# A change to a kernel

A Trainium2 kernel in Tile. Each change is traced through the code before it is run; then its result is given, and at the end why.

## The inputs

From the reference program:

~~~python
D_MODEL = 1024
BATCH = 1
SEQ = 256
DEPTH = 2
N_META = 16
HG_HEADS = 8
HG_DK = 128
HG_DV = D_MODEL // HG_HEADS
HG_DIM_K = HG_HEADS * HG_DK
HG_DIM_V = HG_HEADS * HG_DV
CHUNK = 16
PAD_FRONT = (-N_META) % CHUNK
CONV_DIM = D_MODEL
CONV_WIDTH = 31
D_FF = 2816
N_EXPERTS = 8
TOP_K = 2
D_FF_EXPERT = 3584
N_DENSE = (DEPTH + 1) // 2
N_MOE = DEPTH // 2
DN_ALPHA = (2 * DEPTH) ** 0.25
DN_BETA = (8 * DEPTH) ** -0.25
LN_EPS = 1e-5
RMS_EPS = 1e-6
OFF_Q = 0
OFF_F = OFF_Q + HG_DIM_K
OFF_I = OFF_F + HG_DIM_K
OFF_OG = OFF_I + HG_DIM_V
OFF_CV = OFF_OG + HG_DIM_V
OFF_CG = OFF_CV + CONV_DIM
OFF_GA = OFF_CG + CONV_DIM
OFF_GB = OFF_GA + D_MODEL
IN_COLS = OFF_GB + D_MODEL
kernel_name = "hgrn2_conformer_gated_moe_deepnorm"
~~~

The reference program's inputs, by name, type and shape:

~~~text
x: float32 [1, 256, 1024]
meta_tokens: float32 [16, 1024]
ln_in_g: float32 [1024]
ln_in_b: float32 [1024]
w_in: float32 [2, 1024, 8192]
lower_bounds: float32 [2, 1024]
hg_norm_g: float32 [2, 1024]
w_hg_out: float32 [2, 1024, 1024]
conv_w: float32 [2, 31, 1024]
conv_b: float32 [2, 1024]
conv_ln_g: float32 [2, 1024]
conv_ln_b: float32 [2, 1024]
w_conv_out: float32 [2, 1024, 1024]
w_out: float32 [2, 1024, 1024]
ln1_g: float32 [2, 1024]
ln1_b: float32 [2, 1024]
ffn_w_gate: float32 [1, 1024, 2816]
ffn_w_up: float32 [1, 1024, 2816]
ffn_w_down: float32 [1, 2816, 1024]
moe_router: float32 [1, 1024, 8]
moe_w_gate: float32 [1, 8, 1024, 3584]
moe_w_up: float32 [1, 8, 1024, 3584]
moe_w_down: float32 [1, 8, 3584, 1024]
ln2_g: float32 [2, 1024]
ln2_b: float32 [2, 1024]
~~~

## The kernel

This version passes the check below. Parts that the changes do not touch are left out, as marked.

~~~python
from contextlib import ExitStack
import concourse.bass as bass
import concourse.tile as tile
from concourse import mybir
from concourse.masks import make_identity
F32 = mybir.dt.float32
F32R = mybir.dt.float32r
I32 = mybir.dt.int32
U8 = mybir.dt.uint8
AF = mybir.ActivationFunctionType
ALU = mybir.AluOpType
AX = mybir.AxisListType
PSUM = bass.MemoryType.PSUM
P = 128
D = 1024
KB = D // P
NM = 16
S = 256
T = NM + S
# ... lines 20 to 23 left out
NE = 8
FFE = 3584
# ... lines 26 to 29 left out
CW = 256
CAP = 128
VECS = ["ln_in_g", "ln_in_b", "lower_bounds", "hg_norm_g", "conv_b", "conv_ln_g", "conv_ln_b",
        "ln1_g", "ln1_b", "ln2_g", "ln2_b"]
def f32(ap):
    return ap.bitcast(F32)
# ... lines 36 to 58 left out
    def activation(self, out, in_, func, **k):
        need = self.SETS.get(func)
        if need and need != self.now:
            self.eng.preload_act_table_set(need)
            self.now = need
        return self.eng.activation(out, in_, func, **k)
class Trunk:
    def __init__(self, ctx, tc, I, out, dbg=None):
        self.ctx, self.tc, self.nc, self.I, self.out = ctx, tc, tc.nc, I, out
        self.dbg = dbg or {}
        pool = lambda name, bufs, **k: ctx.enter_context(tc.tile_pool(name=name, bufs=bufs, **k))
# ... lines 70 to 72 left out
        self.hs = pool("halves", 17)
        self.tp = pool("temps", 6)
        self.sp = pool("small", 2)
        self.dp = tc.tile_pool(name="mixer", bufs=1)
        self.mp = None
        self.ps = pool("psum", 3, space=PSUM)
# ... lines 79 to 81 left out
        self.stream, self.fill, self.pend = [], [], []
        self.t_pe = self.t_dve = 0.0
        self.V = Priced(self.nc.vector, self)
        self.A = Tables(self.nc.scalar)
    def name(self, s="t"):
        self.n += 1
        return f"{s}{self.n}"
    def half(self, n, dt=F32, nm="hs", k=4):
        return self.hs.tile([P, k, n], dt, tag="hs", name=self.name(nm))
    def wide(self, n):
        return self.hs.tile([P, 4, n], F32, tag="wide", name=self.name("wide"), bufs=2)
    def halves(self, n, dt=F32, nm="hs"):
        return Halves([self.half(n, dt, nm), self.half(n, dt, nm)])
    def tmp(self, shape, dt=F32):
        return self.tp.tile(shape, dt, tag="tmp", name=self.name("tmp"))
    def mm(self, shape=(P, 512)):
        return self.ps.tile(list(shape), F32, tag="mm", name=self.name("mm"))
    def ca(self, shape=(P, 512)):
        return self.pc.tile(list(shape), F32, tag="ca", name=self.name("ca"))
    def st(self, shape=(P, 512)):
        return self.pst.tile(list(shape), F32, tag="st", name=self.name("st"))
    def pump(self):
        if self.stream:
            try:
                next(self.stream[0])
            except StopIteration:
                self.stream.pop(0)
        self.t_dve = max(self.t_dve, self.t_pe - 6.0)
        while self.fill and self.t_dve < self.t_pe:
            try:
                next(self.fill[0])
            except StopIteration:
                self.fill.pop(0)
    def drain(self, fill=True):
        while self.stream:
            try:
                next(self.stream[0])
            except StopIteration:
                self.stream.pop(0)
        while fill and self.fill:
            try:
                next(self.fill[0])
            except StopIteration:
                self.fill.pop(0)
    def flush(self):
        pend, self.pend = self.pend, []
        for f in pend:
            f()
# ... lines 130 to 132 left out
    def dumph(self, name, hv, n, lo=None):
        if name in self.dbg:
            for i in range(2):
# ... lines 136 to 138 left out
                if lo is not None:
                    self.nc.vector.tensor_tensor(t, a, f32(lo.t[i]), op=ALU.add)
# ... lines 141 to 143 left out
    def split(self, hi, lo, src, eng=None):
        self.A.activation(hi, src, AF.Copy)
        (eng or self.V).tensor_tensor(lo, src, f32(hi), op=ALU.subtract)
    def plan(self):
        I = self.I
# ... lines 149 to 151 left out
        def layer(l):
            wi = I["w_in"][l]
            mat = {n: (wi, i * D) for i, n in enumerate(["Q", "F", "I", "OG", "CV", "CG", "GA", "GB"])}
            mat["CO"], mat["HO"], mat["WO"] = [(I[n][l], 0) for n in ("w_conv_out", "w_hg_out", "w_out")]
            for n, j in self.order:
                w, c = mat[n]
                u.append(cols(w, c + j * CW))
# ... lines 159 to 163 left out
        for j in range(FF // CW):
            u.append(cols(I["ffn_w_gate"][0], j * CW))
            u.append(cols(I["ffn_w_up"][0], j * CW))
        wd = I["ffn_w_down"][0]
        for c in range(4):
            for a, b in ((0, 8), (8, 16), (16, 22)):
                u.append(wd[a * P:b * P, c * CW:(c + 1) * CW].rearrange("(k p) n -> p k n", p=P))
# ... lines 171 to 175 left out
    def load_ahead(self, upto):
        while len(self.loaded) < min(upto, len(self.units)):
            src = self.units[len(self.loaded)]
            t = self.rawp.tile([P, 2048], F32, tag="raw", name=self.name("raw"))
            k, n = src.shape[1], src.shape[2]
            v = t[:, :k * n].rearrange("p (k n) -> p k n", k=k)
            self.nc.sync.dma_start(v, src)
            self.loaded.append((t, k, n))
    def prep(self, upto):
        while len(self.ready) < min(upto, len(self.units)):
# ... lines 186 to 189 left out
            hi = self.wp.tile([P, 2048], F32R, tag="whi", name=self.name("whi"))
# ... lines 191 to 193 left out
            self.ready.append([a[:, :m].rearrange("p (k n) -> p k n", k=k) for a in (hi, lo)])
# ... lines 195 to 202 left out
    def gemm(self, x, lo, n, evac, psums=None, start=True, stop=True, kmap=None, kouter=False):
        nc = self.nc
        whi, wlo = self.unit()
        k = whi.shape[1]
        kmap = kmap or list(range(k))
        ps = psums or [self.mm((P, n)) for _ in range(2)]
        its = [(i, c) for i in range(k) for c in range(2)] if kouter else [(i, c) for c in range(2) for i in range(k)]
        for j, (i, c) in enumerate(its):
            xh, xl = x[0].blk(kmap[i], lo, lo + n), x[1].blk(kmap[i], lo, lo + n)
            a = slice(c * P, (c + 1) * P)
            first, last = start and i == 0, stop and i == k - 1
            nc.tensor.matmul(ps[c], whi[:, i, a], xh, start=first, stop=False)
            nc.tensor.matmul(ps[c], whi[:, i, a], xl, start=False, stop=False)
            nc.tensor.matmul(ps[c], wlo[:, i, a], xh, start=False, stop=last)
            self.t_pe += 3 * n * 0.000427
            if j == k - 1:
                self.flush()
# ... lines 220 to 222 left out
        if evac:
            self.pend.append(lambda: evac(ps))
        return ps
    def consts(self):
        nc, cp, I = self.nc, self.cp, self.I
        self.ident = cp.tile([P, P], F32, name="ident")
        make_identity(nc, self.ident)
        self.ones = cp.tile([P, P], F32, name="ones")
        nc.vector.memset(self.ones, 1.0 / D)
# ... lines 232 to 236 left out
    def level_masks(self):
        nc, cp = self.nc, self.cp
        self.masks = {}
        for h in (0, 1, 2, 4, 8, 16, 32, 64):
            f = self.tmp([P, P])
            if h == 0:
                nc.vector.tensor_copy(f, self.ident)
# ... lines 244 to 255 left out
    def params(self):
        nc, cp, I = self.nc, self.cp, self.I
        rows = self.tmp([P, P])
# ... lines 259 to 273 left out
        pt = self.st()
        nc.tensor.transpose(pt[:, :P], rows, self.ident)
        self.cols = cp.tile([P, P], F32, name="cols")
        nc.vector.tensor_copy(self.cols, pt[:, :P])
        self.cw = []
        for l in range(2):
            a = I["conv_w"][l].rearrange("j (b p) -> (j b) p", p=P)
            t0, t1 = self.tmp([P, P]), self.tmp([P, P])
            nc.scalar.dma_start(t0, a[0:P])
            nc.scalar.dma_start(t1[:120], a[P:248])
            pt = self.st()
            nc.tensor.transpose(pt[:, 0:P], t0, self.ident)
            nc.tensor.transpose(pt[:, P:248], t1[:120], self.ident[:120, :120])
            c = cp.tile([P, TAPS, KB], F32, name=f"cw{l}")
            nc.vector.tensor_copy(c.rearrange("p j b -> p (j b)"), pt[:, :248])
            self.cw.append(c)
    def col(self, nm, b, l=0):
        i = self.colix[nm] + l * KB + b
        return self.cols[:, i:i + 1]
    def lower_bound(self):
# ... lines 294 to 303 left out
        v.tensor_tensor(s, e0, e1, op=ALU.add)
        v.reciprocal(s, s)
        v.tensor_tensor(p0, e0, s, op=ALU.mult)
        v.tensor_tensor(e1, e1, s, op=ALU.mult)
        v.tensor_tensor(lb, p0, e1, op=ALU.add)
# ... lines 309 to 311 left out
        v.tensor_tensor(z, lb, has, op=ALU.mult)
        v.tensor_scalar(m, has, -1.0, 1.0, op0=ALU.mult, op1=ALU.add)
        v.tensor_tensor(z, z, m, op=ALU.add)
        self.A.activation(z, z, AF.Ln)
        v.tensor_scalar(m, m, -1e30, None, op0=ALU.mult)
        v.tensor_tensor(c[:, 0, :], z, m, op=ALU.add)
        v.tensor_scalar(c[:, 1, :], lb, -1.0, 1.0, op0=ALU.mult, op1=ALU.add)
# ... lines 319 to 325 left out
    def tok_stats(self, t, k):
        nc = self.nc
        st = self.sp.tile([P, 2, 6], F32, tag="bst", name=self.name("bst"))
        for c in range(2):
            nc.vector.bn_stats(st[:k, c, :], t[:k, c * 512:(c + 1) * 512])
        mv = self.sp.tile([P, 2], F32, tag="bmv", name=self.name("bmv"))
        nc.vector.bn_aggr(mv[:k], st[:k].rearrange("p c s -> p (c s)"))
        return mv, self.rstd_col(mv, k)
    def load_tokens(self):
        nc, I = self.nc, self.I
        x, m = I["x"][0], I["meta_tokens"]
        self.xt = []
        for i, (a, k) in enumerate(((0, 128), (128, 128), (256, 16))):
            t = self.hs.tile([P, D], F32, tag="hs", name=self.name("xt"))
# ... lines 340 to 344 left out
            self.xt.append((t, a, k))
    def input_norm(self):
        nc = self.nc
        for t, a, k in self.xt:
            mv, r = self.tok_stats(t, k)
            nc.vector.tensor_scalar(t[:k], t[:k], mv[:k, 0:1], r[:k], op0=ALU.subtract, op1=ALU.mult)
        hi, lo = self.halves(T, F32R, "h_hi"), self.halves(T, F32R, "h_lo")
        for b in range(KB):
            pt = self.mm((P, T))
            for t, a, k in self.xt:
                nc.tensor.transpose(pt[:, a:a + k], t[:k, b * P:(b + 1) * P], self.ident[:k, :k])
            f = self.tmp([P, T])
            nc.vector.tensor_scalar(f, pt, self.col("ln_in_g", b), self.col("ln_in_b", b),
                                    op0=ALU.mult, op1=ALU.add)
            self.split(hi.blk(b), lo.blk(b), f)
        return hi, lo
    def norm_sums(self, s, r, first, eng=None):
        nc = self.nc
        s1, s2 = s
        if first:
            self.A.activation(s1, r, AF.Copy)
            self.A.activation(s2, r, AF.Square)
        else:
            q = self.tmp(list(r.shape))
            self.A.activation(q, r, AF.Square)
            eng = eng or self.V
            eng.tensor_tensor(s1, s1, r, op=ALU.add)
            eng.tensor_tensor(s2, s2, q, op=ALU.add)
    def new_sums(self, n):
        t = self.tp.tile([P, 2, n], F32, tag="sums", name=self.name("sums"), bufs=1)
        return t[:, 0, :], t[:, 1, :]
    def norm_stats(self, s, n):
        nc = self.nc
        mu, e2 = self.st((P, n)), self.st((P, n))
        nc.tensor.matmul(mu, self.ones, s[0], start=True, stop=True)
        nc.tensor.matmul(e2, self.ones, s[1], start=True, stop=True)
        v = self.tmp([P, n])
# ... lines 382 to 384 left out
        rs = self.tp.tile([P, n], F32, tag="rstd", name=self.name("rstd"), bufs=1)
        self.A.activation(v, v, AF.Ln, bias=self.eps[:, 0:1])
        self.A.activation(rs, v, AF.Exp, scale=-0.5)
        return mu, rs
    def normed(self, r, mu, rs):
        t = self.tmp(list(r.shape))
        self.V.tensor_tensor(t, r, mu, op=ALU.subtract)
        self.V.tensor_tensor(t, t, rs, op=ALU.mult)
        return t
    def post_norm(self, r, s, g, b):
# ... lines 395 to 397 left out
        for i in range(KB):
            t = self.normed(r.blk(i), mu, rs)
            f = self.tmp([P, T])
# ... lines 401 to 403 left out
    def residual(self, r, h, ps, i, s):
        t = self.tmp([P, T])
        self.V.scalar_tensor_tensor(t, f32(h[1].blk(i)), ALPHA, ps, op0=ALU.mult, op1=ALU.add)
        self.V.scalar_tensor_tensor(r.blk(i), f32(h[0].blk(i)), ALPHA, t, op0=ALU.mult, op1=ALU.add)
        self.norm_sums(s, r.blk(i), i == 0)
    def conv(self, l, u, ready, s, t0, n, out):
        nc = self.nc
        cw = self.cw[l]
        for j in range(4):
# ... lines 413 to 415 left out
            acc = [self.st((P, n)) for _ in range(2)]
            for tap in range(TAPS):
                for c in range(2):
                    b = 2 * j + c
                    src = u.blk(b, t0 + tap, t0 + tap + n)
                    w = cw[:, tap, b:b + 1]
                    if tap == 0:
                        self.V.tensor_scalar(acc[c], src, w, self.col("conv_b", b, l), op0=ALU.mult, op1=ALU.add)
                    else:
                        self.V.scalar_tensor_tensor(acc[c], src, w, acc[c], op0=ALU.mult, op1=ALU.add)
                yield
            for c in range(2):
                b = 2 * j + c
                y = u.blk(b, 0, n)
                self.A.activation(y, acc[c], AF.Copy)
# ... lines 431 to 435 left out
        for b in range(KB):
            t = self.normed(u.blk(b, 0, n), mu, rs)
            f = self.tmp([P, n])
# ... lines 439 to 441 left out
    def forget(self, l, ps, j, c, k):
        nc, V = self.nc, self.V
        e = self.tmp([P, 2, T])
        z = self.tmp([P, 2, T])
        for i in range(2):
            self.A.activation(e[:, i, :], ps[i], AF.Abs)
        self.A.activation(e, e, AF.Exp, scale=-1.0)
        self.A.activation(e, e, AF.Ln, bias=1.0)
        b0 = 2 * j % 4
        cc, kk = c[:, b0:b0 + 2, :], k[:, b0:b0 + 2, :]
        w = None
        if l == 1:
            w = self.tmp([P, 2, T])
# ... lines 455 to 459 left out
        self.A.activation(kk, z, AF.Exp)
        if l == 0:
            return
        e = self.tmp([P, 2, T])
        self.A.activation(e, w, AF.Abs)
        self.A.activation(e, e, AF.Exp, scale=-1.0)
        self.A.activation(e, e, AF.Ln, bias=1.0)
        for i in range(2):
            b = 2 * j + i
            V.tensor_scalar(kk[:, i, :], kk[:, i, :], self.omlb[:, b:b + 1], None, op0=ALU.mult)
        V.scalar_tensor_tensor(w, w, 0.0, e, op0=ALU.max, op1=ALU.add)
        V.tensor_tensor(cc, cc, w, op=ALU.add)
    def values(self, ps, j):
        nc = self.nc
        for i in range(2):
            self.A.activation(self.itmp[i][:, :T], ps[i], AF.Copy)
        def turn():
            for i in range(2):
                pt = self.ca()
                for a in range(3):
                    nc.tensor.transpose(pt[:, a * P:(a + 1) * P], self.itmp[i][:, a * P:(a + 1) * P], self.ident)
                self.A.activation(self.v[:, :, 2 * j + i, :], pt[:, :384].rearrange("p (a v) -> p a v", a=3), AF.Copy)
        self.pend.append(turn)
    def attention(self, hf, c, k, q):
# ... lines 484 to 486 left out
        kq = [self.half(T, nm="kq") for _ in range(2)]
        banks = {}
        def mm_level(lev, ks, qs, tail):
            b = banks[lev] = []
            for blk in range(2):
                p = self.ca((P, 4, P))
# ... lines 493 to 495 left out
                b.append(p)
            self.t_pe += 1.8
            if tail:
                p = self.ca((P, 4, NM))
                for i in range(4):
                    nc.tensor.matmul(p[:NM, i, :], ks[:, i, S:T], qs[:, i, S:T], start=True, stop=True)
                b.append(p)
                self.t_pe += 0.35
        def keep(lev, h):
            b = banks.pop(lev)
            m = self.masks[h]
            for p, dst in zip(b, (a0[:, :, 0:P], a1[:, :, 0:P])):
                V.copy_predicated(dst, m[:, None, :].to_broadcast([P, 4, P]), p)
            if len(b) == 3:
                V.copy_predicated(a2, m[:NM, None, :NM].to_broadcast([NM, 4, NM]), b[2][:NM])
        def level(lev, h):
# ... lines 512 to 519 left out
            (cl, cr), (kl, _), (_, qr), (tl, tr) = parts(c), parts(k), parts(q), parts(t)
            last = (cl[:, :, h - 1:h] if h <= 8 else cl[:, :, :, h - 1:h]).to_broadcast(list(cl.shape))
            def one():
                if h > 1:
                    V.tensor_tensor(tl, last, cl, op=ALU.subtract)
# ... lines 525 to 527 left out
                else:
                    self.A.activation(tl, kl, AF.Copy)
            def two():
                V.tensor_tensor(cr, cr, last, op=ALU.add)
                V.tensor_tensor(tr, tr, qr, op=ALU.mult)
                if h > 1:
                    V.tensor_tensor(tl, tl, kl, op=ALU.mult)
            return one, two, lambda: mm_level(lev, t, t, h <= 8), lambda: keep(lev, h)
        def join_128(lev):
            t = kq[lev % 2]
            last = c[:, :, P - 1:P].to_broadcast([P, 4, P])
            def one():
                V.tensor_tensor(t[:, :, :P], last, c[:, :, :P], op=ALU.subtract)
                self.A.activation(t[:, :, P:T], c[:, :, P:T], AF.Exp)
                self.A.activation(t[:, :, :P], t[:, :, :P], AF.Exp)
            def two():
                V.tensor_tensor(c[:, :, P:S], c[:, :, P:S], last, op=ALU.add)
                V.tensor_tensor(t[:, :, P:T], t[:, :, P:T], q[:, :, P:T], op=ALU.mult)
                V.tensor_tensor(t[:, :, :P], t[:, :, :P], k[:, :, :P], op=ALU.mult)
            def three():
                p = self.ca((P, 4, P))
# ... lines 549 to 551 left out
                banks[lev] = p
            return one, two, three, lambda: self.A.activation(a0[:, :, P:2 * P], banks.pop(lev), AF.Copy)
        def join_256(lev):
            t, tq = kq[lev % 2], kq[1 - lev % 2]
            last = c[:, :, S - 1:S].to_broadcast([P, 4, S])
            def one():
                V.tensor_tensor(t[:, :, :S], last, c[:, :, :S], op=ALU.subtract)
                self.A.activation(t[:, :, :S], t[:, :, :S], AF.Exp)
            def two():
                V.tensor_tensor(t[:, :, :S], t[:, :, :S], k[:, :, :S], op=ALU.mult)
            def three():
                p = self.ca((P, 2, 4, NM))
# ... lines 564 to 568 left out
                banks[lev] = p
            def four():
                p = banks.pop(lev)
                V.tensor_copy(a0[:, :, S:T], p[:, 0])
                V.tensor_copy(a1[:, :, P:P + NM], p[:, 1])
            return one, two, three, four
        none = lambda: None
        steps = [(none, none, lambda: mm_level(-1, k, q, True), lambda: keep(-1, 0))]
        steps += [level(i, h) for i, h in enumerate((1, 2, 4, 8, 16, 32, 64))]
# ... lines 578 to 590 left out
    def heads(self, sog, o, t0, n):
        nc, V = self.nc, self.V
        prev = None
        for hd in range(NH + 1):
            if prev:
                ph, pp, sq = prev
                ms = self.ca((P, n))
                nc.tensor.matmul(ms, self.ones_h, sq, start=True, stop=True)
            cur = None
            if hd < NH:
                p = self.ca((P, T))
# ... lines 602 to 606 left out
            if prev:
                rs = self.tmp([P, n])
                self.A.activation(rs, ms, AF.Ln, bias=self.eps[:, 1:2])
                self.A.activation(rs, rs, AF.Exp, scale=-0.5)
                f = self.tmp([P, n])
                V.tensor_tensor(f, pp[:, t0:T], rs, op=ALU.mult)
                V.tensor_tensor(f, f, sog.blk(ph), op=ALU.mult)
                self.split(o[0].blk(ph), o[1].blk(ph), f)
            prev = None
            if cur:
                sq = self.tmp([P, n])
# ... lines 618 to 620 left out
    def mixer(self, l, h):
# ... lines 622 to 625 left out
        u = Halves([self.wide(T + PADL) for _ in range(2)])
# ... lines 627 to 629 left out
        self.fill.append(self.conv(l, u, ready, self.new_sums(n), t0, n, yc))
        c = Halves([None, None])
        k, q = Halves([None, None]), Halves([None, None])
        sg = {}
        def gate(ps, j):
            sg[j] = self.tmp([P, 2, T])
            for i in range(2):
                self.A.activation(sg[j][:, i, :], ps[i], AF.Sigmoid)
        def value(ps, j):
            for i in range(2):
                V.tensor_tensor(u.blk(2 * j + i, PADL, T + PADL), ps[i], sg[j][:, i, :], op=ALU.mult)
            ready.add(j)
        def copy_out(dst, fn=None):
            def f(ps, j):
                for i in range(2):
                    self.A.activation(dst.blk(2 * j + i), ps[i], AF.Copy)
# ... lines 646 to 653 left out
        def qfi(hf):
# ... lines 655 to 662 left out
            if hf == 0:
                self.flush()
                for nm, x in (("c", c), ("k", k), ("q", q)):
                    self.dumph(f"{nm}{l}", Halves([x.t[0], x.t[0]]), T)
            self.pend.append(lambda: self.stream.append(self.attention(hf, c.t[hf], k.t[hf], q.t[hf])))
# ... lines 668 to 673 left out
        def gained(hf):
            self.A.activation(sog.t[hf], sog.t[hf], AF.Silu)
            for b in range(4 * hf, 4 * hf + 4):
                self.A.activation(sog.blk(b), sog.blk(b), AF.Copy, scale=self.col("hg_norm_g", b, l))
# ... lines 678 to 685 left out
        while self.fill:
            try:
                next(self.fill[0])
            except StopIteration:
                self.fill.pop(0)
        self.dumph(f"yc{l}", yc[0], n, yc[1])
        o = self.halves(n, F32R, "o_hi"), self.halves(n, F32R, "o_lo")
        self.stream.append(self.heads(sog, o, t0, n))
        def conv_out(ps, j):
            for i in range(2):
                b = 2 * j + i
                V.tensor_tensor(m.blk(b), m.blk(b), ps[i], op=ALU.mult)
        for j in range(4):
            self.gemm(yc, 0, n, lambda ps, j=j: conv_out(ps, j))
        self.flush()
# ... lines 701 to 703 left out
        def merge(ps, j):
            for i in range(2):
                b = 2 * j + i
                f = self.tmp([P, n])
                V.tensor_tensor(f, ga.blk(b), ps[i], op=ALU.mult)
                V.tensor_tensor(f, f, m.blk(b), op=ALU.add)
# ... lines 710 to 712 left out
        self.flush()
        self.dumph(f"mx{l}", mx[0], n, mx[1])
        return mx
    def out_proj0(self, h, mx):
        r, s = Halves([self.wide(T) for _ in range(2)]), self.new_sums(T)
        def evac(ps, j):
            for i in range(2):
                self.residual(r, h, ps[i], 2 * j + i, s)
        for j in range(4):
            self.gemm(mx, 0, T, lambda ps, j=j: evac(ps, j), kouter=j == 0)
        self.flush()
        return self.post_norm(r, s, "ln1_g", "ln1_b")
    def ffn(self, h):
        nc, V = self.nc, self.V
        nb = FF // P
        gh = [self.half(T, F32R, "f_hi") for _ in range((nb + 3) // 4)]
        gl = [self.half(T, F32R, "f_lo") for _ in range((nb + 3) // 4)]
        hid = Halves(gh), Halves(gl)
        gs = {}
        def gate(ps, j):
            gs[j] = self.tmp([P, 2, T])
            for i in range(2):
                self.A.activation(gs[j][:, i, :], ps[i], AF.Silu)
        def up(ps, j):
            f = self.tmp([P, 2, T])
            for i in range(2):
                b = 2 * j + i
                V.tensor_tensor(f[:, i, :], gs[j][:, i, :], ps[i], op=ALU.mult)
                self.split(hid[0].blk(b), hid[1].blk(b), f[:, i, :])
        for j in range(FF // CW):
            self.gemm(h, 0, T, lambda ps, j=j: gate(ps, j), kouter=j == 0)
            self.gemm(h, 0, T, lambda ps, j=j: up(ps, j))
        self.flush()
        r, s = Halves([self.wide(T) for _ in range(2)]), self.new_sums(T)
        def evac(ps, c):
            for i in range(2):
                self.residual(r, h, ps[i], 2 * c + i, s)
        for c in range(4):
            ps = None
            for a, b in ((0, 8), (8, 16), (16, 22)):
                ps = self.gemm(hid, 0, T, (lambda ps, c=c: evac(ps, c)) if b == 22 else None, psums=ps,
                               start=a == 0, stop=b == 22, kmap=list(range(a, b)), kouter=c == 0)
        self.flush()
        return self.post_norm(r, s, "ln2_g", "ln2_b")
    def bcast_rows(self, *names):
# ... lines 758 to 764 stand in the diff
        nc = self.nc
        mv, rs = self.tok_stats(r, P)
        nc.vector.tensor_scalar(r, r, mv[:, 0:1], rs, op0=ALU.subtract, op1=ALU.mult)
        nc.vector.tensor_tensor(r, r, self.gb[g], op=ALU.mult)
        nc.vector.tensor_tensor(r, r, self.gb[b], op=ALU.add)
    def residual_tok(self, h):
        nc = self.nc
        res = [self.hs.tile([P, D], F32, tag="wide", name=self.name("res"), bufs=2) for _ in range(2)]
        for b in range(KB):
            f = self.tmp([P, S])
            nc.vector.tensor_tensor(f, f32(h[0].blk(b, NM, T)), f32(h[1].blk(b, NM, T)), op=ALU.add)
            pt = self.ca()
            for tt in range(2):
                nc.tensor.transpose(pt[:, tt * P:(tt + 1) * P], f[:, tt * P:(tt + 1) * P], self.ident)
            for tt in range(2):
                self.A.activation(res[tt][:, b * P:(b + 1) * P], pt[:, tt * P:(tt + 1) * P], AF.Copy, scale=ALPHA)
        return res
    def out_proj1(self, mx, res):
        nc = self.nc
        def evac(ps, j):
            for tt in range(2):
                v = res[tt][:, j * CW:(j + 1) * CW]
                nc.vector.tensor_tensor(v, ps[tt], v, op=ALU.add)
        for j in range(4):
            whi, wlo = self.unit()
            ps = []
            for tt in range(2):
                p = self.mm((P, CW))
                for k in range(KB):
                    a = mx[0].blk(k, tt * P, (tt + 1) * P), mx[1].blk(k, tt * P, (tt + 1) * P)
                    nc.tensor.matmul(p, a[0], whi[:, k, :], start=k == 0, stop=False)
                    nc.tensor.matmul(p, a[0], wlo[:, k, :], start=False, stop=False)
                    nc.tensor.matmul(p, a[1], whi[:, k, :], start=False, stop=k == KB - 1)
                ps.append(p)
            self.flush()
            self.prep(self.used + 2)
            self.pend.append(lambda ps=ps, j=j: evac(ps, j))
        self.flush()
        for tt in range(2):
            self.tok_norm(res[tt], "ln1_g", "ln1_b")
        return res
    def moe_consts(self):
        nc, cp, I = self.nc, self.cp, self.I
        self.iota = cp.tile([P, 2 * P], F32, name="iota")
        nc.gpsimd.iota(self.iota, pattern=[[1, 2 * P]], base=0, channel_multiplier=0, allow_small_or_imprecise_dtypes=True)
        self.before = cp.tile([P, P], F32, name="before")
# ... lines 811 to 815 left out
        self.tie = cp.tile([P, NE, NE], F32, name="tie")
        nc.gpsimd.memset(self.tie, 1.0)
        nc.gpsimd.affine_select(out=self.tie, in_=self.tie, compare_op=ALU.is_ge, fill=0.0, base=-1,
                                pattern=[[1, NE], [-1, NE]], channel_multiplier=0)
        self.rt = cp.tile([P, KB, NE], F32, name="rt")
        nc.gpsimd.dma_start(self.rt, I["moe_router"][0].rearrange("(k p) e -> p k e", p=P))
    def rank(self, out, x):
        v = self.nc.vector
        gt = self.tmp([P, NE, NE])
        eq = self.tmp([P, NE, NE])
        xj = x[:, None, :].to_broadcast([P, NE, NE])
        xe = x[:, :, None].to_broadcast([P, NE, NE])
        v.tensor_tensor(eq, xj, xe, op=ALU.is_equal)
        v.tensor_tensor(gt, xj, xe, op=ALU.is_gt)
        v.tensor_tensor(eq, eq, self.tie, op=ALU.mult)
        v.tensor_tensor(gt, gt, eq, op=ALU.add)
        v.tensor_reduce(out, gt, axis=AX.X, op=ALU.add)
    def route(self, ht):
        nc, cp = self.nc, self.cp
        v = nc.vector
        lp = self.st((P, 2, NE))
        for tt in range(2):
            for g in range(2):
                pt = self.ca((P, 4, P))
                for i in range(4):
                    k = 4 * g + i
                    nc.tensor.transpose(pt[:, i, :], ht[tt][:, k * P:(k + 1) * P], self.ident)
                hT = self.tmp([P, 4, P])
                if g:
                    self.A.activation(hT, pt, AF.Copy)
                else:
                    v.tensor_copy(hT, pt)
                for i in range(4):
                    nc.tensor.matmul(lp[:, tt, :], hT[:, i, :], self.rt[:, 4 * g + i, :],
                                     start=g + i == 0, stop=g == 1 and i == 3)
        small = lambda nm, sh: cp.tile(sh, F32, name=nm)
        lg, rk, sel = small("lg", [P, 2, NE]), small("rk", [P, 2, NE]), small("sel", [P, 2, NE])
        v.tensor_copy(lg, lp)
        for tt in range(2):
            self.rank(rk[:, tt], lg[:, tt])
        v.tensor_scalar(sel, rk, 1.5, None, op0=ALU.is_lt)
        pp = self.st((P, 3, NE))
# ... lines 858 to 862 left out
        cnt, er = small("cnt", [P, NE]), small("er", [P, NE])
        v.tensor_copy(cnt, pp[:, 2, :])
        self.rank(er, cnt)
        at = small("at", [P, NE, NE])
        v.tensor_tensor(at, er[:, None, :].to_broadcast([P, NE, NE]),
                        self.iota[:, :NE, None].to_broadcast([P, NE, NE]), op=ALU.is_equal)
        def sorted_by_count(out, x):
            t = self.tmp([P, NE, NE])
            v.tensor_tensor(t, at, x[:, None, :].to_broadcast([P, NE, NE]), op=ALU.mult)
            v.tensor_reduce(out, t, axis=AX.X, op=ALU.add)
        ei, n = small("ei", [P, 2, NE]), cp.tile([P, 2, NE], I32, name="ein")
        sorted_by_count(ei[:, 0], self.iota[:, :NE])
        v.tensor_copy(n[:, 0], ei[:, 0])
        self.expert = [nc.values_load(n[0:1, 0, p:p + 1], engines=[mybir.EngineType.SP], min_val=0, max_val=NE - 1)
                       for p in range(NE)]
        key, self.key = small("key", [P, 2, NE]), small("keyp", [P, 2, NE])
        v.scalar_tensor_tensor(key, pp[:, 0:2, :], 1.0, sel, op0=ALU.add, op1=ALU.mult)
        v.tensor_scalar(key, key, -1.0, None, op0=ALU.add)
        for tt in range(2):
            sorted_by_count(self.key[:, tt], key[:, tt])
        self.prep_moe = lambda: self.gates(lg, sel, sorted_by_count)
        sorted_by_count(ei[:, 1], cnt)
        v.tensor_copy(n[:, 1], ei[:, 1])
        self.count = n[:, 1]
    def gates(self, lg, sel, sorted_by_count):
        nc, v = self.nc, self.nc.vector
        small = lambda nm, sh: self.cp.tile(sh, F32, name=nm)
        mx, ex, sm = small("mx", [P, 2]), small("ex", [P, 2, NE]), small("sm", [P, 2])
        v.tensor_reduce(mx, lg, axis=AX.X, op=ALU.max)
        v.tensor_tensor(ex, lg, mx[:, :, None].to_broadcast([P, 2, NE]), op=ALU.subtract)
        self.A.activation(ex, ex, AF.Exp)
        v.tensor_tensor(ex, ex, sel, op=ALU.mult)
        v.tensor_reduce(sm, ex, axis=AX.X, op=ALU.add)
        v.reciprocal(sm, sm)
        v.tensor_tensor(ex, ex, sm[:, :, None].to_broadcast([P, 2, NE]), op=ALU.mult)
        self.gate = small("gatep", [P, 2, NE])
        for tt in range(2):
            sorted_by_count(self.gate[:, tt], ex[:, tt])
    def moe_units(self, seq):
        I = self.I
        G = FFE // 512
        u = []
        for kind, p, g in seq:
            e = bass.ds(self.expert[p], 1)
            for h in range(2):
                if kind == "d":
                    r = (4 * g + 2 * h) * P
                    src = I["moe_w_down"][0, e, r:r + 2 * P, :]
                else:
                    src = I["moe_w_gate" if kind == "g" else "moe_w_up"][0, e, 4 * h * P:(4 * h + 4) * P, g * 512:(g + 1) * 512]
# ... lines 913 to 926 stand in the diff
            for i, p in enumerate(ps):
                self.nc.vector.tensor_scalar(oh[:, tt, i, :], self.iota[:, :width], key[:, tt, p:p + 1], None,
                                             op0=ALU.is_equal)
        return oh
# ... lines 931 to 963 stand in the diff
                f()
        else:
            self.tasks += todo
# ... lines 967 to 976 stand in the diff
        if kind != "d":
            x = self.x[p][0]
            banks = [self.mm((P, 512)) for _ in range(2 if wide else 1)]
        if kind == "d":
            fh, fl = self.hid.pop((p, g))
        for h in range(2):
            whi, wlo = self.unit()
            if kind == "d":
                for j, y in enumerate(self.y[p]):
                    for i in range(2):
                        b = 2 * h + i
# ... lines 988 to 994 stand in the diff
            else:
                for j in range(4 if wide else 1):
                    for i in range(4):
                        a, b = x[0](4 * h + i), x[1](4 * h + i)
                        first, last = h == 0 and i == 0, h == 1 and i == 3
                        if wide:
                            dst = banks[j // 2][:, (j % 2) * CW:(j % 2 + 1) * CW]
                            w = slice(j * P, (j + 1) * P)
                            first = first and j % 2 == 0
                            nc.tensor.matmul(dst, whi[:, i, w], a, start=first, stop=False, skip_group_check=True)
                            nc.tensor.matmul(dst, whi[:, i, w], b, start=False, stop=False, skip_group_check=True)
                            nc.tensor.matmul(dst, wlo[:, i, w], a, start=False, stop=last, skip_group_check=True)
                        else:
                            nc.tensor.matmul(banks[0], a, whi[:, i, :], start=first, stop=False)
                            nc.tensor.matmul(banks[0], a, wlo[:, i, :], start=False, stop=False)
                            nc.tensor.matmul(banks[0], b, whi[:, i, :], start=False, stop=last)
            if h == 0:
                self.flush()
            self.prep(self.used + 2)
        if kind == "g":
# ... lines 1015 to 1035 stand in the diff
                self.hid[p, g] = fh, fl
# ... lines 1037 to 1043 stand in the diff
                pt = self.ca((P, 4, P))
                for i in range(4):
                    nc.tensor.transpose(pt[:, i, :], f[:, i * P:(i + 1) * P], self.ident)
                def split():
                    self.split(fh, fl, pt)
                    self.hid[p, g] = fh, fl
                self.pend.append(split)
            self.pend2.append(turn)
    def finish(self, p):
        nc = self.nc
        ys = self.y.pop(p)
        _, box, i = self.x[p]
        oh = box["oh"]
        width = oh.shape[3]
        parts = []
        for y in ys:
            yh, yl = self.four(F32R), self.four(F32R)
            for c in range(2):
                w = slice(c * 512, (c + 1) * 512)
                self.split(yh[:, w], yl[:, w], y[c])
            parts.append((yh, yl))
        m = len(ys)
        ot = self.tmp([P, m, 2, P], F32R)
        def turn():
            pt = self.ca((P, m, 2, P))
            for j in range(m):
                for tt in range(2):
                    nc.tensor.transpose(pt[:, j, tt, :], f32(oh[:, tt, i, j * P:(j + 1) * P]), self.ident)
            self.pend.append(lambda: self.A.activation(ot, pt, AF.Copy))
        def back(tt, c):
            def f():
                w = slice(c * 512, (c + 1) * 512)
                z = self.ca((P, 512))
                k = 0
                for j in range(m):
                    for part in parts[j]:
                        nc.tensor.matmul(z, ot[:, j, tt, :], part[:, w], start=k == 0, stop=k == 2 * m - 1)
                        k += 1
                a = self.acc[tt][:, w]
                self.pend.append(lambda: nc.vector.scalar_tensor_tensor(a, z, self.gate[:, tt, p:p + 1], a,
                                                                        op0=ALU.mult, op1=ALU.add))
            return f
        self.tasks = [turn] + [back(tt, c) for tt in range(2) for c in range(2)] + self.tasks
    def second(self):
# ... lines 1088 to 1101 stand in the diff
            if self.tasks:
# ... lines 1103 to 1112 stand in the diff
            for tt in range(2):
                self.split(hh[tt], hl[tt], ht[tt])
            self.parts = hh, hl
            self.wide = {0}
            self.gather([0], self.key, 2 * CAP, now=True)
            self.prep_moe()
# ... lines 1119 to 1126 stand in the diff
        self.wide = set()
        def rest(p):
            self.gather([p], key2, CAP, now=True)
            seq = self.moe_seq([p])
            self.units += self.moe_units(seq)
            self.moe_run(seq, {})
        n1 = nc.values_load(self.count[0:1, 1:2], min_val=0, max_val=S)
        with self.tc.If(n1 > CAP):
            rest(1)
            n2 = nc.values_load(self.count[0:1, 2:3], min_val=0, max_val=S)
            with self.tc.If(n2 > CAP):
                rest(2)
        for tt in range(2):
            self.tok_norm(ht[tt], "ln2_g", "ln2_b")
            nc.sync.dma_start(self.out[0, tt * P:(tt + 1) * P, :], ht[tt])
    def run(self):
        nc, cp = self.nc, self.cp
        self.plan()
        self.load_tokens()
        self.load_ahead(3)
        self.consts()
        self.params()
        h = self.input_norm()
        self.dumph("h0", h[0], T, h[1])
        self.lower_bound()
        self.level_masks()
        dp = self.dp.__enter__()
        self.v = dp.tile([P, 3, NH, P], F32, name="v")
        self.att0 = dp.tile([P, NH, T], F32, name="att0")
        self.att1 = dp.tile([P, NH, P + NM], F32, name="att1")
        self.att2 = dp.tile([NM, NH, NM], F32, name="att2")
        for t in (self.att0, self.att1, self.att2):
            nc.gpsimd.memset(t, 0.0)
        self.itmp = [dp.tile([P, 384], F32, name=f"itmp{i}") for i in range(2)]
        for t in self.itmp:
            nc.gpsimd.memset(t[:, T:], 0.0)
        self.moe_consts()
        with self.tc.manual_schedule():
# ... lines 1165 to 1172 left out
        self.mp = self.ctx.enter_context(self.tc.tile_pool(name="moe", bufs=2))
        with self.tc.manual_schedule():
            self.bcast_rows("ln1_g", "ln1_b")
            ht = self.out_proj1(mx, self.residual_tok(h))
        for tt in range(2):
            self.dump(f"h3_{tt}", ht[tt])
        self.moe(ht)
def trunk(tc, I, out, dbg=None):
# ... lines 1181 to 1185 left out
def kernel(**inputs):
# ... lines 1187 to 1191 left out
    for name in _INS:
        a = np.ascontiguousarray(inputs[name])
        arrays[f"in_{name}_dram"] = a
        aps[name] = nc.dram_tensor(f"in_{name}_dram", a.shape, mybir.dt.from_np(a.dtype), kind="ExternalInput").ap()
    out = nc.dram_tensor("out_0_dram", (1, S, D), F32, kind="ExternalOutput").ap()
# ... lines 1197 to 1200 left out
~~~

## The check

Each version is built for the chip and then run in the instruction-level simulator with its race detector on. The run must end, and the outputs must be finite and agree with the reference within bounds. A version can fail by a data race, a semaphore race, a deadlock, NaN or inf, wrong values, a read of memory that it has not written, or a refusal by the build. The simulator fills memory that was never written with NaN and refuses most reads of bytes that still belong to an earlier tile. Tile gives a tile its slot at its first write; tiles of one tag take their slots in the order in which the code first writes them, while other ready work may be reordered; a deadlock over slots is found when the kernel is built.

## Change 1, to the kernel above

~~~diff
--- before.py
+++ after.py
@@ -758,7 +758,7 @@
         nc = self.nc
         self.gb = {}
         for nm in names:
-            t = self.mp.tile([P, D], F32, tag="gb", name=self.name("gb"))
+            t = self.four(F32)
             nc.gpsimd.dma_start(t, self.I[nm][1:2, :].to_broadcast([P, D]))
             self.gb[nm] = t
     def tok_norm(self, r, g, b):
@@ -913,14 +913,24 @@
                 u.append(src.rearrange("e (k p) n -> p (e k) n", p=P))
         return u
     @staticmethod
-    def moe_seq(positions):
+    def moe_seq(positions, wide=False):
         G = FFE // 512
-        seq, last = [], None
-        for p in positions:
+        seq = [("g", 0, 0), ("u", 0, 0)] if wide else []
+        held = [("d", 0, 0)] if wide else []
+        for n, p in enumerate(positions):
+            more = wide and n + 1 < G
             for g in range(G):
-                seq += [("g", p, g), ("u", p, g)] + ([("d", *last)] if last else [])
-                last = p, g
-        return seq + [("d", *last)]
+                seq += [("g", p, g)] + held + [("u", p, g)]
+                held = []
+                if g:
+                    seq.append(("d", p, g - 1))
+                if more and g == 2:
+                    seq.append(("g", 0, n + 1))
+            if more:
+                seq.append(("u", 0, n + 1))
+                held = [("d", 0, n + 1)]
+            seq.append(("d", p, G - 1))
+        return seq
     def one_hot(self, ps, key, width):
         oh = self.mp.tile([P, 2, len(ps), width], F32R, tag="oh", name=self.name("oh"), bufs=2)
         for tt in range(2):
@@ -931,33 +941,37 @@
     def gather(self, ps, key, width, now=False):
         nc = self.nc
         n = len(ps) * width
-        xs, box = [[None, None], [None, None]], {}
+        per = D // width
+        xs, box = {}, {}
         def tiles():
             box["oh"] = self.one_hot(ps, key, width)
-            for part in range(2):
-                for j in range(2):
-                    xs[part][j] = self.hs.tile([P, 4, n], F32R, tag="hs", name=self.name("xg"))
+            for p in ps:
+                for part in range(2):
+                    for j in range(KB // per):
+                        xs[p, part, j] = self.hs.tile([P, per, width], F32R, tag="hs", name=self.name("xg"))
         def slice_(kk, part):
             def f():
                 if kk + part == 0:
                     tiles()
                 src, oh = self.parts[part], box["oh"]
-                pt = self.ca((P, 2, n))
+                pt = self.ca((P, 2, len(ps), width))
                 for i in range(2):
                     k = 2 * kk + i
                     for tt in range(2):
-                        nc.tensor.matmul(pt[:, i, :], src[tt][:, k * P:(k + 1) * P], oh[:, tt], start=tt == 0, stop=tt == 1)
-                dst = xs[part][kk // 2][:, 2 * (kk % 2):2 * (kk % 2) + 2, :]
-                if part:
-                    self.pend.append(lambda: self.A.activation(dst, pt, AF.Copy))
-                else:
-                    self.pend.append(lambda: nc.vector.tensor_copy(dst, pt))
+                        nc.tensor.matmul(pt[:, i], src[tt][:, k * P:(k + 1) * P], oh[:, tt], start=tt == 0, stop=tt == 1)
+                def evac():
+                    for i, p in enumerate(ps):
+                        dst = xs[p, part, 2 * kk // per][:, 2 * kk % per:2 * kk % per + 2, :]
+                        if part:
+                            self.A.activation(dst, pt[:, :, i], AF.Copy)
+                        else:
+                            nc.vector.tensor_copy(dst, pt[:, :, i])
+                self.pend.append(evac)
                 if now:
                     self.flush()
             return f
         for i, p in enumerate(ps):
-            self.x[p] = [[lambda k, part=part, i=i: xs[part][k // 4][:, k % 4, i * width:(i + 1) * width]
-                          for part in range(2)], box, i]
+            self.x[p] = [[lambda k, part=part, p=p: xs[p, part, k // per][:, k % per, :] for part in range(2)], box, i]
         todo = [slice_(kk, part) for kk in range(4) for part in range(2)]
         if now:
             for f in todo:
@@ -967,10 +981,10 @@
     def moe_item(self, kind, p, g, wide):
         nc = self.nc
         G = FFE // 512
-        if kind == "d" and g == 0:
+        if kind == "d" and wide:
+            self.y[p] = [[self.ca((P, 512)) for _ in range(2)], [self.st((P, 512)) for _ in range(2)]]
+        elif kind == "d" and g == 0:
             self.y[p] = [[self.st((P, 512)) for _ in range(2)]]
-            if wide:
-                self.y[p].append([self.ca((P, 512)) for _ in range(2)])
         while kind == "d" and (p, g) not in self.hid:
             self.flush()
             self.second()
@@ -988,7 +1002,7 @@
                         w = slice(j * P, (j + 1) * P)
                         for c in range(2):
                             cc = slice(c * 512, (c + 1) * 512)
-                            first, last = g == 0 and b == 0, g == G - 1 and b == 3
+                            first, last = b == 0 and (wide or g == 0), b == 3 and (wide or g == G - 1)
                             nc.tensor.matmul(y[c], fh[:, b, w], whi[:, i, cc], start=first, stop=False)
                             nc.tensor.matmul(y[c], fh[:, b, w], wlo[:, i, cc], start=False, stop=False)
                             nc.tensor.matmul(y[c], fl[:, b, w], whi[:, i, cc], start=False, stop=last)
@@ -1015,21 +1029,36 @@
             self.pend.append(lambda: self.silu(p, g, banks))
         elif kind == "u":
             self.pend.append(lambda: self.times(p, g, banks, wide))
+        elif wide:
+            self.pend.append(lambda: self.gain(p, g, self.y[p]))
         elif g == G - 1:
             self.pend.append(lambda: self.finish(p))
+    def gain(self, p, g, ys):
+        if g == 0:
+            self.sum = [self.four(F32) for _ in ys]
+        for s, y in zip(self.sum, ys):
+            for c in range(2):
+                w = s[:, c * 512:(c + 1) * 512]
+                if g == 0:
+                    self.A.activation(w, y[c], AF.Copy)
+                else:
+                    self.nc.vector.tensor_tensor(w, w, y[c], op=ALU.add)
+        if g == FFE // 512 - 1:
+            self.y[p] = [[s[:, c * 512:(c + 1) * 512] for c in range(2)] for s in self.sum]
+            self.finish(p)
     def silu(self, p, g, banks):
         t = self.four(F32) if len(banks) == 2 else self.tmp([P, 512])
         for i, b in enumerate(banks):
             self.A.activation(t[:, i * 512:(i + 1) * 512], b, AF.Silu)
-        self.sg = t
+        self.sg[p] = t
     def four(self, dt):
-        return self.mp.tile([P, D], dt, tag="four", name=self.name("four"), bufs=4)
+        return self.mp.tile([P, D], dt, tag="four", name=self.name("four"), bufs=6)
     def times(self, p, g, banks, wide):
         nc = self.nc
         if wide:
             f = self.four(F32)
             for i, b in enumerate(banks):
-                nc.vector.tensor_tensor(f[:, i * 512:(i + 1) * 512], self.sg[:, i * 512:(i + 1) * 512], b, op=ALU.mult)
+                nc.vector.tensor_tensor(f[:, i * 512:(i + 1) * 512], self.sg[p][:, i * 512:(i + 1) * 512], b, op=ALU.mult)
             fh, fl = [self.hs.tile([P, 4, CW], F32R, tag="hs", name=self.name("fw")) for _ in range(2)]
             def split():
                 self.split(fh, fl, f.rearrange("p (b n) -> p b n", b=4))
@@ -1037,7 +1066,7 @@
             self.pend2.append(split)
         else:
             f = self.tmp([P, 512])
-            nc.vector.tensor_tensor(f, self.sg, banks[0], op=ALU.mult)
+            nc.vector.tensor_tensor(f, self.sg[p], banks[0], op=ALU.mult)
             fs = self.hs.tile([P, 2, 4, P], F32R, tag="hs", name=self.name("fs"))
             fh, fl = fs[:, 0], fs[:, 1]
             def turn():
@@ -1088,14 +1117,17 @@
         late, self.pend2 = self.pend2, []
         for f in late:
             f()
-    def moe_run(self, seq, start):
-        for kind, p, g in seq:
+    def moe_run(self, seq, start, ahead=0):
+        for n, (kind, p, g) in enumerate(seq):
             if kind == "g" and g == 0 and p in start:
                 start[p]()
             self.moe_item(kind, p, g, p in self.wide)
             self.second()
-            if self.tasks:
-                self.tasks.pop(0)()
+            for _ in range(4 if n < ahead else 1):
+                if self.tasks:
+                    self.tasks.pop(0)()
+                    if n < ahead:
+                        self.flush()
         while self.pend or self.pend2 or self.tasks:
             self.flush()
             self.second()
@@ -1103,10 +1135,10 @@
                 self.tasks.pop(0)()
     def moe(self, ht):
         nc = self.nc
-        self.x, self.y, self.hid, self.tasks, self.pend2, self.acc = {}, {}, {}, [], [], ht
+        self.x, self.y, self.hid, self.sg, self.tasks, self.pend2, self.acc = {}, {}, {}, {}, [], [], ht
         with self.tc.manual_schedule():
             self.route(ht)
-            seq = self.moe_seq(range(NE))
+            seq = self.moe_seq(range(1, NE), True)
             self.units += self.moe_units(seq)
             self.load_ahead(self.used + 3)
             hh, hl = [[self.hs.tile([P, D], F32R, tag="hs", name=self.name("hp")) for _ in range(2)] for _ in range(2)]
@@ -1119,8 +1151,9 @@
             self.prep(self.used + 2)
             for tt in range(2):
                 nc.gpsimd.tensor_scalar(ht[tt], ht[tt], ALPHA, None, op0=ALU.mult)
-            pairs = {0: [1, 2], 2: [3, 4], 4: [5, 6], 6: [7]}
-            self.moe_run(seq, {p: (lambda q=q: self.gather(q, self.key, CAP)) for p, q in pairs.items()})
+            self.gather([1, 2], self.key, CAP)
+            pairs = {2: [3, 4], 4: [5, 6], 6: [7]}
+            self.moe_run(seq, {p: (lambda q=q: self.gather(q, self.key, CAP)) for p, q in pairs.items()}, 2)
             self.bcast_rows("ln2_g", "ln2_b")
         key2 = self.cp.tile([P, 2, NE], F32, name="key2")
         nc.vector.tensor_scalar(key2, self.key, -float(CAP), None, op0=ALU.add)
~~~

### Trace

1. Hunks in order.
- `bcast_rows`: the rows move from tag "gb" to tag "four" in pool `moe`.
- `moe_seq`: wide position 0 is spread among positions 1 to 7.
- `gather`: "hs" tiles become one `[P, per, width]` set per position, and the evacuation runs per position.
- `moe_item`: wide "d" opens two "ca" and two "st" banks on every group; start/stop are per group; `gain` is pended.
- `gain` is new: two `four` tiles in `self.sum`, then `finish`.
- `silu`/`times`: `self.sg` is keyed by position. `four`: bufs 4 to 6.
- `moe_run`: `ahead` pops up to four tasks with flushes.
- `moe`: sequence over `range(1, NE)`, first gather before the run, the ln2 rows after it.

2. Space. Tag "gb" had 2 bufs of 4096 bytes and "four" had 4, so 24576 bytes. Now "four" has 6, again 24576. The gather tiles are at most 4*256*4 = 4096 bytes (width 256: per = 4; width 128: per = 8). "hs" holds `[P, D]` tiles of 4096 bytes and `half(T)` tiles of 4*272*4 = 4352, so its size is unchanged. No growth.

3. Gather indices. Width 128: per = 8, KB // per = 1, so j = 0; kk = 3 gives index 6 // 8 = 0 and blocks 6:8. Width 256: per = 4, kk = 2 gives index 1, blocks 0:2. The reader uses `xs[p, part, k // per][:, k % per, :]`, which matches. `pt` is 2*2*128 = 512 fp32, one bank. With n = 256 each `i` group starts and stops before the next opens, and a finished group is never added to again, so the bank-wide clear of bits is harmless. Indexing closes.

4. Sequence with G = 7. Start: g(0,0), u(0,0), g(1,0), d(0,0), u(1,0), g(1,1), u(1,1), d(1,0), g(1,2), u(1,2), d(1,1), g(0,1). End of position 1: g(1,6), u(1,6), d(1,5), u(0,1), d(1,6); then g(2,0), d(0,1), u(2,0). End of position 6: u(0,6), d(6,6); then g(7,0), d(0,6), u(7,0). Position 7 has `more` false. Every wide group 0 to 6 gets its g, u and d. Complete.

5. Does wide "d" find its operand? u(0,1) pends `times`; d(1,6) flushes it after h == 0 and appends `split` to `pend2`; `second()` after that item runs it and sets `self.hid[0, 1]`. d(0,1) comes two items later. For d(0,0), the g(1,0) item plays the same part. Present in time.

6. Are the "st" banks shared badly? y[1] is read by `finish(1)`, pended by d(1,6) and flushed inside g(2,0), before d(0,1) writes "st". `gain` is flushed inside u(2,0), before d(2,0). PE waits there only on ACT and DVE reads whose inputs PE has already issued. "ca" and "mm" behave alike: by its data, no reader of a pending bank needs a later matmul. The bufs count of `pc` is on a line left out, and nothing here turns on it.

7. The "four" tag, middle trip. `self.sum` holds 2 slots from gain(0,0) on. `silu(0,1)` makes 3, `times` f makes 4; after `split` 2 remain. `finish(1)` inside g(2,0) adds yh and yl: 4. Its five tasks go out after g(2,0), d(0,1), u(2,0), g(2,1), u(2,1), and the parts are free before the next silu. At most 4 here.

8. The "four" tag at the last wide group. d(6,6) pends `finish(6)`. The flush inside g(7,0) runs it, so parts(6) takes 2 slots and `self.tasks = [turn, back x4]`. Each item pops one, since n >= ahead: turn(6) after g(7,0), back(0,0) of 6 after d(0,6). Backs (0,1), (1,0) and (1,1) of 6 remain, and each still reads both tiles of parts(6).

9. u(7,0) flushes after h == 0. `gain(0, 6, ...)` was pended by d(0,6) and is first in the list. It adds into `self.sum`, sees g == 6, sets `self.y[p]` to views of the two sums, and calls `self.finish(p)`. In use: sum0, sum1, parts(6) hi and lo, which is 4. Earlier silu and f tiles and the ln1 rows have had their last reads.

10. Inside `finish(0)`, m = 2. For y0, yh0 and yl0 take slots 5 and 6. After both halves sum0 is no longer read, so yh1 takes its slot. Next comes the first write of yl1, the DVE subtract in `split`, which reads `y[c]` = sum1. In use: sum1, parts(6) hi and lo, yh0, yl0, yh1, all 6. Can one be freed first? sum1 cannot, because this subtract reads it. yh0, yl0 and yh1 are read by the backs of position 0 and cannot.

11. Can parts(6) be freed first? Their remaining readers are the three backs in `self.tasks`. But `finish` ends with `self.tasks = [turn] + [back(tt, c) ...] + self.tasks`, so position 0's turn and four backs go in front of them. Each back of position 0 loops `for j in range(m)` over `parts[j]`, yl1 included. The section is inside `manual_schedule()`, so PE cannot pass these to reach the backs of 6.

12. The cycle: yl1's first write waits for a parts(6) slot; that slot waits for back(0,1) and later of 6 on PE; those stand behind back(0,0) of 0, which reads yl1. This section is inside `manual_schedule()`, and nothing printed swaps the backs. Even a schedule free to reorder would have to move PE work out of the written order. In the version before, wide `finish` read PSUM and the four slots held only its own four parts at that point, so this pressure is new.

13. Remaining places. After the run the ln2 rows hold 2 slots, and each `rest(p)` writes 2 more with wide empty: at most 4 of 6 live at once. `self.sg[p]` is set by `silu` before `times` of the same p reads it: g(0,1) stores key 0 while position 1 uses key 1. The `ahead` loop flushes after each pop, so the evacuation of [1, 2] is issued before g(1,0) reads it: eight tasks in two items. ACT reading `pt` and writing SBUF is legal, as is the DVE add of one PSUM and one SBUF input in `gain`.

14. Weighing. One fault stands: seven "four" tiles needed with six slots at gain(0,6), closed into a cycle by the tasks put in front. It depends on no timing, and it should be met when the slots are given out at build. No data fault was found ahead of it. The forecast is a deadlock over slots. The doubt left is whether the scheduler could pull the three backs of position 6 forward.

Verdict before the run: it deadlocks (chance of passing: 7 in 100).

### Result

The version deadlocked.

~~~text
DeadlockException: Deadlock detected!
Tile oh1500_11941 (needed by I-11942, InstTensorScalarPtr from kernel.py::938) is waiting for a slot of tag 'oh' of pool 'moe' (bufs=2); all of that tag's slots are held by oh1182_10100, oh1211_10296.
Tile whi1511_11992 (needed by I-11994, InstActivation from kernel.py::64) is waiting for a slot of tag 'whi' of pool 'wsplit' (bufs=3); all of that tag's slots are held by whi1494_11914, whi1497_11932, whi1508_11974.
Tile raw1507_11972 (needed by I-11973, InstDMACopy from kernel.py::182) is waiting for a slot of tag 'raw' of pool 'raw' (bufs=3); all of that tag's slots are held by raw1485_11885, raw1493_11912, raw1496_11930.
If the tiles on a line above must be live at the same time, raise bufs= for their tag or give some of them another tag.
  line 1230, in kernel: with tile.TileContext(nc) as tc:
~~~

## Trying a fix

Tag "oh" has bufs=2, and oh1500 finds both slots held by oh1182 and oh1211, likely the one-hots of gather([0]) and gather([1, 2]). finish(0) still transposes box["oh"], and the change moved it from before position 2 to `gain` at g == 6. Position 2 needs the pair [1, 2] for finish(2), so gather([3, 4]), queued at g(2,0), wants a third. The whi and raw lines are stalls behind it. A repair can shorten oh1182's life or add 2048 bytes; rebuilding the one-hot from `self.key` just before finish(0) needs no space. Behind this stands the "four" cycle of steps 10 to 12: the backs of position 6 can be issued before finish(0) writes its parts. `gain` is the one place for both.

~~~diff
--- before.py
+++ after.py
@@ -1045,4 +1045,8 @@
                     self.nc.vector.tensor_tensor(w, w, y[c], op=ALU.add)
         if g == FFE // 512 - 1:
+            while self.tasks:
+                self.tasks.pop(0)()
+                self.flush()
+            self.x[p][1]["oh"] = self.one_hot([p], self.key, 2 * CAP)
             self.y[p] = [[s[:, c * 512:(c + 1) * 512] for c in range(2)] for s in self.sum]
             self.finish(p)
~~~

oh1182 ends with its gather, so at most two one-hots live; the rebuilt one takes the slot of [5, 6] after turn(6). With the three backs of 6 issued first, finish(0) needs two sums and four parts, six slots. The nested flush runs inside u(7,0); one older z still waits for its evacuation, so two "ca" slots suffice. No space is added. The doubt is a further slot cycle in tags "hs" or "tmp" that the early deadlock hid. Chance of passing: 80 in 100.

The patched version passed the check.

The run confirms that both cures together clear the check; the patched version was not run on a chip. It cures the slot cycle, but neither cure was tested alone. The three remaining backs of position 6 now go out inside u(7,0), not one per item, and the one-hot is computed twice. "`gain` is the one place for both" is false for "oh": `moe` could transpose it right after `gather([0], ...)`, into a tile kept for `finish(0)`. That tile would take 2048 bytes per partition through the whole run, and the printed lines do not show whether they are free.

## Why change 1 failed

The rule is from the message: a third tile of a tag waits while both slots are held. Each holder is last read by a `turn` that stands on PE behind the matmuls reading the new tile. PE keeps matmul order (the Trainium skill's PSUM page), and the section is manually scheduled. The earlier kernel ran d(0,6) before position 2, so one slot came free in time.

On a chip. The build stops while the instructions are being ordered, so no program exists and nothing reaches a chip.

The trace in hindsight. The outcome was right but by a wrong cause: steps 7 to 12 follow tag "four", from step 8 on at the last wide group and gain(0,6), while the message names "oh", met near d(2,0).

Step 14, "One fault stands", is false: there is also the third "oh" tile against two slots, and it comes first. Step 5 is off in one detail that changes nothing: the `ahead` loop after u(0,0) already flushes `times` of (0,0), and g(1,0) gives only the `second()` that runs its `split`. Step 7 lists the five tasks of `finish(1)` and stops one pop before the fatal `slice_`, which is popped sixth, after d(2,0); no step counts "oh".

The "four" count recounts correctly, at seven for six slots. No run showed it by itself: the first deadlock came before it, and the patched version mends both.

To carry over. When a change stretches one item's life across others, list every tile that its last step still reads, the one-hot included, and count each tag's slots at the next allocation, not only the tags that the diff edits.
